# A change to a kernel

A Trainium2 kernel in raw Bass. Each change is traced through the code before it is run; then its result is given, and at the end why.

## The inputs

From the reference program:

~~~python
D_MODEL = 2048
BATCH = 1
SEQ = 256
DEPTH = 1
DEC_BATCH = 8
DEC_SEQ = 1
PAST_LEN = 1024
PAGE_SIZE = 128
N_ATTN_HEADS = 16
HEAD_DIM = 64
ATTN_WIDTH = N_ATTN_HEADS * HEAD_DIM
MOBA_BLOCK = 256
MOBA_TOPK = 3
Q_SWEEP = 16
D_INNER = D_MODEL
SSM_HEADDIM = 64
N_SSM_HEADS = D_INNER // SSM_HEADDIM
N_SSM_GROUPS = 8
D_STATE = 128
CONV_WIDTH = 4
CONV_DIM = D_INNER + 2 * N_SSM_GROUPS * D_STATE
SSD_CHUNK = 128
D_FF = -(-8 * D_MODEL // (3 * 256)) * 256
EPS = 1e-6
IN_PROJ_DIM = 3 * ATTN_WIDTH + D_INNER + CONV_DIM + N_SSM_HEADS + 2 * D_MODEL
kernel_name = "moba_mamba2_gated_parallel_decoder_step"
_drawn_inputs = setup_inputs
def setup_inputs(seed: int = 0) -> dict:
    key = jax.random.key(seed)
    ks = jax.random.split(key, 28)
    f32 = jnp.float32
    n_pages = PAST_LEN // PAGE_SIZE
    n_used = DEC_BATCH * n_pages
    n_phys = n_used + (n_used + 3) // 4
    def nrm(k, shape, scale=1.0):
        return scale * jax.random.normal(k, shape, f32)
    def gain(k, n):
        return 1.0 + 0.05 * jax.random.normal(k, (DEPTH, n), f32)
    page_table = jax.random.permutation(ks[6], n_phys)[:n_used].reshape(DEC_BATCH, n_pages).astype(jnp.int32)
    dt0 = jnp.exp(jax.random.uniform(ks[11], (DEPTH, N_SSM_HEADS), f32, math.log(1e-3), math.log(1e-1)))
    dt_bias = dt0 + jnp.log(-jnp.expm1(-dt0))
    a_log = jnp.log(jax.random.uniform(ks[12], (DEPTH, N_SSM_HEADS), f32, 1.0, 16.0))
    return {
        "x_prompt": nrm(ks[0], (BATCH, SEQ, D_MODEL)),
        "x_sample": nrm(ks[1], (DEC_BATCH, DEC_SEQ, D_MODEL)),
        "cache_k": nrm(ks[2], (DEPTH, n_phys, PAGE_SIZE, N_ATTN_HEADS, HEAD_DIM)),
        "cache_v": nrm(ks[3], (DEPTH, n_phys, PAGE_SIZE, N_ATTN_HEADS, HEAD_DIM)),
        "state_conv": nrm(ks[4], (DEPTH, DEC_BATCH, CONV_WIDTH - 1, CONV_DIM)),
        "state_ssm": nrm(ks[5], (DEPTH, DEC_BATCH, N_SSM_HEADS, SSM_HEADDIM, D_STATE), 0.3),
        "page_table": page_table,
        "norm_mix_pre": gain(ks[7], D_MODEL),
        "w_in": nrm(ks[8], (DEPTH, D_MODEL, IN_PROJ_DIM), D_MODEL ** -0.5),
        "conv_w": nrm(ks[9], (DEPTH, CONV_WIDTH, CONV_DIM), CONV_WIDTH ** -0.5),
        "conv_b": nrm(ks[10], (DEPTH, CONV_DIM), 0.01),
        "dt_bias": dt_bias,
        "a_log": a_log,
        "d_skip": 1.0 + 0.05 * jax.random.normal(ks[13], (DEPTH, N_SSM_HEADS), f32),
        "ssm_norm": gain(ks[14], D_INNER),
        "w_attn_out": nrm(ks[15], (DEPTH, ATTN_WIDTH, D_MODEL), ATTN_WIDTH ** -0.5),
        "w_ssm_out": nrm(ks[16], (DEPTH, D_INNER, D_MODEL), D_INNER ** -0.5),
        "w_out": nrm(ks[17], (DEPTH, D_MODEL, D_MODEL), D_MODEL ** -0.5),
        "norm_mix_post": gain(ks[18], D_MODEL),
        "norm_ffn_pre": gain(ks[19], D_MODEL),
        "w_gate": nrm(ks[20], (DEPTH, D_MODEL, D_FF), D_MODEL ** -0.5),
        "w_up": nrm(ks[21], (DEPTH, D_MODEL, D_FF), D_MODEL ** -0.5),
        "w_down": nrm(ks[22], (DEPTH, D_FF, D_MODEL), D_FF ** -0.5),
        "norm_ffn_post": gain(ks[23], D_MODEL),
    }
def setup_inputs(seed=0):
    import zlib
    import numpy as np
    out = dict(_drawn_inputs(seed))
    spreads = {}
    factors = {'conv_b': 3.569}
    for name, (base, spread) in spreads.items():
        noise = np.random.default_rng([zlib.crc32(name.encode()), seed]).standard_normal(out[name].shape)
        drawn = base * np.exp(spread * noise) if base else spread * noise
        out[name] = __import__('jax').numpy.asarray(drawn.astype(out[name].dtype))
    for name, factor in factors.items():
        out[name] = (out[name] * factor).astype(out[name].dtype)
    return out
~~~

## The kernel

This version passes the check below. Parts that the changes do not touch are left out, as marked.

~~~python
import concourse.bass as bass
from concourse import mybir
from contextlib import ExitStack
fp32 = mybir.dt.float32
f32r = mybir.dt.float32r
i32 = mybir.dt.int32
ALU = mybir.AluOpType
ACT = mybir.ActivationFunctionType
AX = mybir.AxisListType
P = 128
D = 2048
KT = D // P
TP = 256
NB = 8
T = TP + NB
HEADS = 16
HD = 64
AW = HEADS * HD
AT = AW // P
SH = 32
NG = 8
NST = 128
XT = 16
CT = XT + 2 * NG
FF = 5632
FT = FF // P
PAST = 1024
PG = 128
NPG = PAST // PG
# ... lines 30 to 35 left out
KG = 8
# ... lines 37 to 40 left out
def bass_hybrid_decoder_layer(nc, a, o):
    ctx = ExitStack()
    with ctx:
        def sem(name):
            return ctx.enter_context(nc.semaphore(name))
        base = (nc.sbuf_base + 63) // 64 * 64
        room = [base]
        def keep(name, shape, dt=fp32):
            n = 4
            for s in shape[1:]:
                n *= s
            t = nc.alloc_sbuf_tensor_at(name, shape, dt, offset=room[0])
            room[0] += (n + 63) // 64 * 64
            return t
        raw = keep("raw", [P, LOADS, KG, 256])
        w_lo = nc.alloc_sbuf_tensor_at("w_lo", [P, LOADS, KG, 256], f32r, offset=base)
        w_hi = keep("w_hi", [P, RING, KG, P], f32r)
        ident = keep("ident", [P, P])
        ones = keep("ones", [P, P])
# ... lines 60 to 67 stand in the diff
        conv_k = keep("conv_k", [P, 4, CT])
        conv_bias = keep("conv_bias", [P, CT])
# ... lines 70 to 80 left out
        def at(name, shape, dt, offset):
            n = 4
            for s in shape[1:]:
                n *= s
            assert arena + offset + n <= room_end, (name, arena + offset + n - room_end)
            return nc.alloc_sbuf_tensor_at(name, shape, dt, offset=arena + offset)
        K = 1024
        TB = T * 4
# ... lines 89 to 91 left out
        attn = at("attn", [P, AT, T], fp32, A0)
        U0 = A0 + AT * TB
        u = at("u", [P, KT, T], fp32, U0)
        kT = at("kT", [P, AT, T], fp32, U0)
        vT = at("vT", [P, AT, T], fp32, U0 + AT * TB)
        R0 = U0 + KT * TB
# ... lines 98 to 101 left out
        dec = at("dec", [P, 2, 512], fp32, R1)
        cexp = at("cexp", [P, 512], fp32, R1 + 4 * K)
        xdt = at("xdt", [P, 2, 256], fp32, R1 + 6 * K)
# ... lines 105 to 107 left out
        hT0 = at("hT0", [P, 256], fp32, R1 + 12 * K)
# ... lines 109 to 112 left out
        kv = at("kv", [P, 4, AW], fp32, V0)
        S0 = V0 + 16 * K
        sc_flat = at("sc_flat", [P, (NPG + 1) * P + HEADS], fp32, S0)
        sc = sc_flat[:, 0:(NPG + 1) * P].rearrange("p (g b h) -> p g b h", b=NB, h=HEADS)
        sc_end = sc_flat[:, (NPG + 1) * P:(NPG + 1) * P + HEADS]
        T0 = S0 + (NPG + 1) * P * 4 + 64
        st = at("st", [P, 3, 4, P], fp32, T0)
# ... lines 120 to 126 stand in the diff
        acum = at("acum", [P, 2, SH], fp32, J1 + 512)
        nacum = at("nacum", [P, 2, SH], fp32, J1 + 768)
# ... lines 129 to 131 left out
        xdts = at("xdts", [P, XT, NB], fp32, J1 + 2432)
        ysam = at("ysam", [P, XT, NB], fp32, J1 + 2944)
# ... lines 134 to 140 stand in the diff
        cst_v = at("cst_v", [7 * XT, P], fp32, U0 + 40 * K + 512)
        dsk = at("dsk", [P, SH], fp32, U0 + 41 * K)
        cneg = at("cneg", [P, P], fp32, U0 + 41 * K + 512)
        ctok = at("ctok", [24, CONVC], fp32, V0)
# ... lines 145 to 158 stand in the diff
        u_sq = at("u_sq", [P, 4, T], fp32, R0 + (KT + 4) * TB)
        a_hi = at("a_hi", [P, AT, T], f32r, U0)
# ... lines 161 to 177 left out
        gemm_ps = [ctx.enter_context(nc.psum_tensor(f"gemm{n}", [P, 512], fp32)) for n in range(4)]
        side = [ctx.enter_context(nc.psum_tensor(f"side{n}", [P, 512], fp32)) for n in range(4)]
        q_row = nc.dram_tensor("q_row", [NB, AW], fp32, kind="Internal").ap()
        bc_row = nc.dram_tensor("bc_row", [4, 4 * NB, P], fp32, kind="Internal").ap()
# ... lines 182 to 247 left out
        ROWS = [evac_at(at_pair["q", 3]) + 1, evac_at(at_pair["k", 1]) + 1, evac_at(at_pair["k", 3]) + 1,
                evac_at(at_pair["v", 1]) + 1, evac_at(at_pair["v", 3]) + 1]
        DT = evac_at(at_pair["dt", 0])
        ATT = ROWS[4] + 3
# ... lines 252 to 258 stand in the diff
        V_AT = [VG[w] + 2 * g for w in range(4) for g in range(NPG)]
        names = (
            "hi_done lo_done mm_done rows_in vecs_in pages_in state_in cs_out consts_made cst_t rows_cp "
            "x_sum2 x_sd x_rs x_half0 x_half1 x_tr h_hi h_lo cst_tr cst_cp row_tr row_cp k_out v_out q_put own_put "
            "dt_act dt_dve dt_tr dt_tok dt_sum dt_ac dt_de ex_mm ex_cp spre_done conv_st conv_tanh xbc_done "
# ... lines 264 to 270 stand in the diff
         x_sum2, x_sd, x_rs, x_half0, x_half1, x_tr, h_hi, h_lo, cst_tr, cst_cp, row_tr, row_cp, k_out, v_out, q_put,
         own_put, dt_act, dt_dve, dt_tr, dt_tok, dt_sum, dt_ac, dt_de, ex_mm, ex_cp, spre_done, conv_st,
         conv_tanh, xbc_done, ct_tr, ct_cp, s_mm, s_max, s_exp, s_rcp, s_norm, pt_mm, pt_cp, pv_mm, attn_cp,
# ... lines 274 to 285 stand in the diff
        st_in = [sem(f"st_in{s}") for s in range(3)]
        st_out = [sem(f"st_out{s}") for s in range(3)]
        MASKS = 16
        def wait(eng, s, v):
            if v > 0:
                eng.wait_ge(s, v)
# ... lines 292 to 294 left out
        def all_freed(eng, kind, i):
            p = at_pair[kind, i]
            for x in (p, p - 1):
                eng.wait_ge(free_out[x % 2], freed(x))
# ... lines 299 to 308 left out
        def by_head(x):
            return x.rearrange("p (h d) -> p h d", d=HD)
# ... lines 311 to 321 left out
        def conv_ready(eng, t):
            eng.wait_ge(xbc_done, conv_nth[t] + 1)
        def bc_tile(w, g):
            return bct[:, g // 2 % 2, 2 * w + g % 2, :]
        def u_psum(g):
# ... lines 327 to 334 stand in the diff
            if j == 3:
# ... lines 336 to 345 left out
        def _(sp):
# ... lines 347 to 349 left out
            def weights(n):
# ... lines 351 to 353 left out
                src = pr.w[kg * KG * P:(kg * KG + kts) * P, pr.col:pr.col + P * pr.halves]
# ... lines 355 to 358 left out
                sp.dma_start(raw[:, s, 0:kts, 0:P * pr.halves], src.rearrange("(k p) n -> p k n", p=P))\
# ... lines 360 to 382 stand in the diff
                return sp.value_load(pages[0:1, NPG * b + g:NPG * b + g + 1], min_val=0,
                                     max_val=a["cache_k"].shape[1] - 1)
            def key_loads(b):
                for m in range(NB * NPG):
# ... lines 387 to 393 left out
                    if g == 0:
                        wait(sp, k_mul, NPG * (n - 1) + 1)
                        sp.dma_start(qb[:, n % 2, :], q_row[n, :].partition_broadcast(P)).then_inc(qb_in, 16)
                    src = kc[bass.ds(page_of(n, g), 1)].rearrange("g p n -> p (g n)")
                    wait(sp, k_red, m - 3)
                    sp.dma_start(page_slot(m), src).then_inc(kv_in[m % 4], 16)
            def value_loads(b):
                for m in range(4 * NPG):
# ... lines 402 to 417 stand in the diff
                return x[n, r * 512:(r + 1) * 512, :].rearrange("(t p) n -> p t n", p=P)
# ... lines 419 to 444 left out
            def gate_rows(b):
# ... lines 446 to 451 left out
                if b == UN[0] + 2:
                    sp.wait_ge(y_mm, NG)
                    sp.wait_ge(fin_mm, NG)
                    sp.wait_ge(y_done, NG)
                    sp.wait_ge(xbc_done, CT)
                    for i in range(8):
# ... lines 458 to 469 stand in the diff
                    for c in range(2):
# ... lines 471 to 511 left out
                sp.wait_ge(st_out[s], 16 * len(range(s, 4 * NB, 3)))
# ... lines 513 to 520 stand in the diff
        def _(gp):
# ... lines 522 to 525 left out
            def drained(ins):
                made[1] += 1
                then(gp, ins, gp_self, made[1])
            made_one(gp.memset(ident[:, :], 0.0))
            made_one(gp.affine_select(out=ident[:, :], in_=ident[:, :], compare_op=ALU.not_equal, fill=1.0, base=0,
                                      pattern=[[-1, P]], channel_multiplier=1))
# ... lines 532 to 539 left out
            gp.dma_start(o["conv_sample"][0, :, 0:2, :], a["state_conv"][0, :, 1:3, :]).then_inc(cs_out, 16)
            drained(gp.affine_select(out=upper[:, :], in_=ones[:, :], compare_op=ALU.is_ge, fill=0.0, base=0,
                                     pattern=[[1, P]], channel_multiplier=-1))
            drained(gp.memset(cneg[:, :], 0.0))
            drained(gp.affine_select(out=cneg[:, :], in_=cneg[:, :], compare_op=ALU.is_ge, fill=NEGF, base=0,
# ... lines 545 to 560 stand in the diff
                drained(gp.tensor_copy(dskip[rows, :], dsk[rows, h:SH:2]))
# ... lines 562 to 570 left out
            def keys(b):
# ... lines 572 to 602 left out
        def _(act):
            def func(out, in_, f=ACT.Copy, **kw):
                return nc.scalar.activation(out, in_, f, **kw)
            self_count = [0]
            def drained(ins):
                self_count[0] += 1
                then(act, ins, act_self, self_count[0])
# ... lines 610 to 644 left out
            def x_first(b):
# ... lines 646 to 649 left out
                if 0 <= n < 8:
                    act.wait_ge(cst_tr, n + 1)
                    src = side[n % 4][:, 0:4 * 3 * NB].rearrange("p (t b w) -> p t b w", t=4, w=3)
                    func(state_t[:, 4 * n:4 * n + 4], src).then_inc(cst_cp, 1)
                if b == 5:
                    act.wait_ge(gp_self, MASKS)
                    func(ident_r[:, :], ident[:, :])
                    drained(func(later_r[:, :], cneg[:, :]))
# ... lines 658 to 672 stand in the diff
                    p = at_pair["dt", 0]
# ... lines 674 to 771 left out
            def softmax(b):
# ... lines 773 to 785 stand in the diff
                    if d == 0:
                        act.wait_ge(fin_mm, NG)
                        act.wait_ge(u_done, 2 * g + 2)
                        act.wait_ge(us_done, g // 2 + 1)
                        wait(act, un_mm, g - 1)
                        for n in range(2):
                            func(u_sq[:, 2 * (g % 2) + n, :], u[:, 2 * g + n, :], ACT.Square).then_inc(un_sq, 1)
                    if d == 3:
                        act.wait_ge(un_mm, g + 1)
                        wait(act, un_mul, 2 * (g - 3))
                        func(un[:, g % 4, :], u_psum(g), ACT.Sqrt, bias=eps[:, 0:1], scale=1.0 / 256).then_inc(un_sd, 1)
                if B_SO <= b < B_SO + 3:
                    n = b - B_SO
                    act.wait_ge(mm_done, B_SO)
                    for t in range((0, 8, 12)[n], (8, 12, 16)[n]):
# ... lines 801 to 811 stand in the diff
                    act.wait_ge(u_lo, KT)
                    for k in range(AT):
                        func(a_hi[:, k, :], attn[:, k, :]).then_inc(a_hi_done, 1)
# ... lines 815 to 847 left out
            def evac(pr, i, p):
                par = p % 2
                for n in range(pr.halves):
# ... lines 851 to 853 left out
                    if pr.kind in ("q", "k", "v"):
                        dst = {"q": attn, "k": kT, "v": vT}[pr.kind]
# ... lines 856 to 858 left out
                    elif pr.kind == "gs":
                        act.wait_ge(spre_done, 1)
                        wait(act, gs_out[i % 2], 16 * (i // 2))
                        func(gst[:, t % 4, :], ps[:, 0:T], ACT.Tanh, scale=0.5).then_inc(free_out[par], 1)
                    elif pr.kind == "ga":
                        func(gate_a[:, t, :], ps[:, 0:T], ACT.Tanh, scale=0.5).then_inc(free_out[par], 1)
                    elif pr.kind in ("x", "b", "c"):
                        t = conv_tile(pr.kind, i, n)
# ... lines 867 to 873 stand in the diff
                        wait(act, u_done, t - 1)
                        func(sq[:, n, :], ps[:, 0:T], ACT.Tanh, scale=0.5).then_inc(z_tanh, 1)
                    elif pr.kind in ("o", "dn"):
                        base = 0 if pr.kind == "o" else KT
                        wait(act, tk_tr, base + t - 1)
# ... lines 879 to 898 left out
            def side_work(b):
# ... lines 900 to 903 left out
                conv_tanh_of(b)
# ... lines 905 to 911 stand in the diff
                rows_of(b, B_O, 8, 0)
# ... lines 913 to 916 left out
        def _(dve):
            v = nc.vector
            self_count = [0]
            def drained(ins):
                self_count[0] += 1
                then(dve, ins, dve_self, self_count[0])
# ... lines 923 to 926 left out
            def mul(out, x, y):
                return v.tensor_tensor(out, x, y, ALU.mult)
# ... lines 929 to 965 left out
            def time_steps(b):
# ... lines 967 to 976 left out
                if b == DT + 13:
# ... lines 978 to 980 left out
                    v.tensor_tensor(dend[:, :, :].rearrange("p c h -> p (c h)"), side[3][:, P + 2 * SH:P + 4 * SH],
# ... lines 982 to 997 stand in the diff
                    d = b - ATT - 5 * i
# ... lines 999 to 1087 left out
            def softmax(b):
# ... lines 1089 to 1116 left out
                if b == SEL + 10:
                    dve.wait_ge(max_mm, 1)
                    v.tensor_tensor(scp, scp, side[3][:, 0:P].unsqueeze(1).to_broadcast(every), ALU.subtract)\
                        .then_inc(p_sub, 1)
                if b == SEL + 12:
                    dve.wait_ge(p_exp, 1)
                    v.tensor_reduce(out=m_w[:, 8, :], in_=scp.rearrange("p g x -> p x g"), axis=AX.X, op=ALU.add)\
                        .then_inc(p_sum, 1)
# ... lines 1125 to 1137 stand in the diff
                        r, n, s = m // NB, m % NB, m % 3
                        dve.wait_ge(stx_done, m + 1)
# ... lines 1140 to 1303 left out
        def _(pe):
            mm = nc.tensor.matmul
            def turn(out, in_):
                k = in_.shape[0]
                if in_.shape[-1] == P:
                    return nc.tensor.transpose(out, in_, ident[0:k, 0:k])
                return mm(out, in_, ident[0:k, 0:k], start=True, stop=True)
# ... lines 1311 to 1374 left out
            def token_rows(b):
# ... lines 1376 to 1395 stand in the diff
                    pe.wait_ge(dt_dve, 3)
# ... lines 1397 to 1418 left out
            def attention(b):
# ... lines 1420 to 1433 stand in the diff
                            ins.then_inc(s_mm, 1)
                    if d == 7:
                        wait(pe, attn_cp, 2 * i)
                        for x in range(2):
                            pe.wait_ge(s_norm, 2 * i + x + 1)
                            for m in range(3):
                                ins = turn(side[2 + x][:, m * P:(m + 1) * P],
                                           att_s[:, 2 * (i % 2) + x, m * P:(m + 1) * P])
# ... lines 1442 to 1455 stand in the diff
                    d = b - SSD[g]
                    j = g // 2
                    if d in (0, 4):
                        c = d // 4
                        if c == 0:
                            pe.wait_ge(attn_cp, 2 * AT)
# ... lines 1462 to 1487 left out
                    if d == 1:
# ... lines 1489 to 1493 left out
                        for h in range(4):
                            ins = mm(side[0][:, h * P:(h + 1) * P], ident_r[:, :], later_r[:, :], start=False, stop=True,
                                     skip_group_check=True)
                        ins.then_inc(r0_mm, 1)
                    if d == 8:
# ... lines 1499 to 1506 left out
                        mm(side[2][:, 256:512], btok[:, 0, :], xw1[:, 0, :], start=True, stop=True).then_inc(cb_mm, 1)
                    if d == 10:
                        pe.wait_ge(m_done, g + 1)
# ... lines 1510 to 1523 stand in the diff
                            mm(out, xw[:, cols], btok[:, 0, :], start=True, stop=False)
                            ins = mm(out, xw1[:, 1, cols], btok[:, 1, :], start=False, stop=True)
                        ins.then_inc(fin_mm, 1)
            def softmax(b):
                if b in (SEL, SEL + 3):
                    n = (b - SEL) // 3
                    pe.wait_ge(attn_cp, 2 * AT)
                    if n == 0:
                        pe.wait_ge(k_red, NB * NPG)
                        pe.wait_ge(own_put, 1)
                    wait(pe, max_dve, n)
                    mm(side[3][:, :], ones[:, :], sc[:, 4 * n:4 * n + 4].rearrange("p g b h -> p (g b h)"),
                       start=True, stop=True).then_inc(sel_mm, 1)
# ... lines 1537 to 1542 stand in the diff
                if b == SEL + 13:
                    pe.wait_ge(p_sum, 1)
                    mm(side[3][:, 0:P], ones[:, :], m_w[:, 8, :], start=True, stop=True).then_inc(p_mm, 1)
            def values(b):
                for m in range(4 * NPG):
# ... lines 1548 to 1574 stand in the diff
                for g in range(NG):
                    if b == UN[g] + 1:
                        pe.wait_ge(y_done, NG)
                        pe.wait_ge(fin_cp, NG)
                        wait(pe, un_sd, g - 2)
                        for n in range(2):
                            pe.wait_ge(un_sq, 2 * g + n + 1)
# ... lines 1582 to 1601 stand in the diff
                    pe.wait_ge(free_out[par], freed(p) - 1 + n)
                    for c in range(3):
                        rows = P if c < 2 else NB
                        ins = mm(side[3][0:rows, 2 * c:2 * c + 2], sq[:, n, c * P:c * P + rows], ones[:, 0:2],
                                 start=(t == 0 and c == 0), stop=(t == KT - 1), skip_group_check=True)
                    ins.then_inc(tk_sum, 1)
# ... lines 1608 to 1673 left out
~~~

## The check

Each version is built for the chip and then run in the instruction-level simulator with its race detector on. The run must end, and the outputs must be finite and agree with the reference within bounds. A version can fail by a data race, a semaphore race, a deadlock, NaN or inf, wrong values, a read of memory that it has not written, or a refusal by the build. The simulator fills memory that was never written with NaN and refuses most reads of bytes that still belong to an earlier tile.

## Change 1, to the kernel above

~~~diff
--- before.py
+++ after.py
@@ -60,8 +60,8 @@
         upper = keep("upper", [P, P])
         ident_r = keep("ident_r", [P, P], f32r)
         later_r = keep("later_r", [P, P], f32r)
-        dmask = keep("dmask", [P, NB])
-        hmask = keep("hmask", [P, HEADS])
+        dmask = keep("dmask", [P, 64])
+        hmask = keep("hmask", [P, 8])
         bsel = keep("bsel", [P, 4])
         eps = keep("eps", [P, 1])
         gains = keep("gains", [P, 5, KT])
@@ -120,7 +120,7 @@
         stx = at("stx", [P, 4, P], fp32, T0 + 6 * K)
         bc = at("bc", [P, 2, 4, P], fp32, T0 + 8 * K)
         J0 = T0 + 12 * K
-        tails = at("tails", [P, CT, 3 + NB], fp32, J0)
+        tails = at("tails", [P, 3 + NB, CT], fp32, J0)
         spre = at("spre", [P, CT, NB], fp32, J0 + CT * 44)
         J1 = J0 + CT * 44 + K
         dtok = at("dtok", [P, 2, 2, SH], fp32, J1)
@@ -134,7 +134,9 @@
         zs = at("zs", [P, XT, NB], fp32, J1 + 3456)
         bcs = at("bcs", [P, 4 * NB], fp32, J1 + 3968)
         bcrow = at("bcrow", [4 * NB, P], fp32, J1 + 4096)
-        own_v = at("own_v", [NB, 512], fp32, J1 + 4608)
+        vs = at("vs", [P, AT, NB], fp32, J1 + 4608)
+        own_t = at("own_t", [P, AT, NB], fp32, J1 + 4864)
+        own_p = at("own_p", [64, 2], fp32, J1 + 5120)
         xtok = at("xtok", [P, 3, D], fp32, U0)
         junk = at("junk", [P, 2, D], fp32, U0 + 24 * K)
         cst_w = at("cst_w", [P, P], fp32, U0 + 40 * K)
@@ -145,14 +147,16 @@
         state_t = at("state_t", [P, CT, NB, 3], fp32, T0)
         sp_w = at("sp_w", [P, 3, CT, NB], fp32, T0 + 3 * K)
         dt_w = at("dt_w", [SH, 6, T], fp32, T0 + 6 * K)
-        stok = at("stok", [NB, 3, AW], fp32, R0)
+        srow = at("srow", [64, 3, P], fp32, R0)
+        qk = at("qk", [64, P], fp32, R0 + 3 * 512)
+        own_s = at("own_s", [64, 2], fp32, R0 + 4 * 512)
         vtok = at("vtok", [P, 2, AW], fp32, R1)
         att_s = at("att_s", [P, 4, 3 * P], fp32, G0 + 8 * K)
         att_pt = at("att_pt", [P, 2, 3 * P], fp32, R1 + 11 * K)
         qb = at("qb", [P, 2, AW], fp32, G0)
         ktok = at("ktok", [P, 2, AW], fp32, G0 + 8 * K)
         m_w = at("m_w", [P, 10, P], fp32, G0 + 8 * K)
-        crow = at("crow", [3 + NB, 2, 512], fp32, T0 + 8 * K)
+        crow = at("crow", [P, 3, P], fp32, T0 + 8 * K)
         gst = at("gst", [P, 4, T], fp32, T0)
         gate_s = at("gate_s", [P, KT, T], fp32, R0)
         un = at("un", [P, 4, T], fp32, R0 + KT * TB)
@@ -252,7 +256,7 @@
         SSD = [104, 116, 127, 138, 149, 160, 171, 182]
         SEL = 134
         CT_AT = 214
-        VG = [150 + 22 * w for w in range(4)]
+        VG = [152 + 22 * w for w in range(4)]
         UN = [193, 195, 197, 199, 201, 203, 205, 207]
         STATE = [118 + 11 * m // 4 for m in range(4 * NB)]
         K_AT = [26 + int(K_PACE * m) for m in range(NB * NPG)]
@@ -264,7 +268,7 @@
             "ct_tr ct_cp s_mm s_max s_exp s_rcp s_norm pt_mm pt_cp pv_mm attn_cp gs_back r1_mm r0_mm "
             "tr_mm mk_mm cb_mm y_mm fin_mm cx_exp e_done bt_cp ht_cp fin_cp xdt_done m_done y_done xw_done fin_out "
             "bcs_cp bc_tr bc_cp bc_out sx_mul stx_done st_sum z_tanh u_done qb_in k_mul k_red sel_mm max_dve max_tr "
-            "max_mm p_sub p_exp p_sum p_mm p_done v_mm vm_done vs_mm v_cp own_in us_done un_sq un_mm un_sd un_mul u_hi u_lo "
+            "max_mm p_sub p_exp p_sum p_mm p_done v_mm vm_done vs_mm v_cp own_mm own_done us_done un_sq un_mm un_sd un_mul u_hi u_lo "
             "a_hi_done a_lo_done ao_sum ao_hi ao_lo tk_sum tk_tr tk_cp0 tk_cp1 tk_sd m_x1 x1_back x1_out x1_in r2_sd "
             "r2_diag r2_mm ff_tanh ff_prod ff_hi ff_lo yo_done y_out dve_self act_self gp_self").split()
         (hi_done, lo_done, mm_done, rows_in, vecs_in, pages_in, state_in, cs_out, consts_made, cst_t, rows_cp,
@@ -274,12 +278,12 @@
          gs_back, r1_mm, r0_mm, tr_mm, mk_mm, cb_mm, y_mm, fin_mm, cx_exp, e_done, bt_cp, ht_cp, fin_cp,
          xdt_done, m_done, y_done, xw_done, fin_out, bcs_cp, bc_tr, bc_cp, bc_out, sx_mul, stx_done, st_sum, z_tanh,
          u_done, qb_in, k_mul, k_red, sel_mm, max_dve, max_tr, max_mm, p_sub, p_exp, p_sum, p_mm, p_done, v_mm, vm_done,
-         vs_mm, v_cp, own_in, us_done, un_sq, un_mm, un_sd, un_mul, u_hi, u_lo, a_hi_done, a_lo_done, ao_sum, ao_hi, ao_lo, tk_sum,
+         vs_mm, v_cp, own_mm, own_done, us_done, un_sq, un_mm, un_sd, un_mul, u_hi, u_lo, a_hi_done, a_lo_done, ao_sum, ao_hi, ao_lo, tk_sum,
          tk_tr, tk_cp0, tk_cp1, tk_sd, m_x1, x1_back, x1_out, x1_in, r2_sd, r2_diag, r2_mm, ff_tanh, ff_prod, ff_hi,
          ff_lo, yo_done, y_out, dve_self, act_self, gp_self) = [sem(n) for n in names]
         free_out = [sem(f"free_out{n}") for n in range(2)]
         gs_out = [sem(f"gs_out{n}") for n in range(2)]
-        ct_out = [sem(f"ct_out{n}") for n in range(2)]
+        ct_out = sem("ct_out")
         loaded = [sem(f"loaded{s}") for s in range(LOADS)]
         x_in = [sem(f"x_in{c}") for c in range(3)]
         kv_in = [sem(f"kv_in{s}") for s in range(4)]
@@ -327,8 +331,7 @@
             return side[g % 3][:, 0:T]
         def page_slot(i):
             return kv[:, i % 4, :]
-        def half_pages(i):
-            return kv[:, 2 * (i % 2):2 * (i % 2) + 2, :].rearrange("p s (u n) -> p (s u) n", n=512)
+        ROW_CP = [1, 3, 6, 8, 11]
         y_order = [(0, 0), (0, 1), (1, 0), (1, 1), (0, 2), (1, 2), (2, 2), (2, 0), (2, 1), (3, 2), (3, 0), (3, 1)]
         def f_part(j, c):
             cols = slice(j * 512, (j + 1) * 512)
@@ -360,23 +363,17 @@
                     .then_inc(loaded[s], 16)
             def row_stores(b):
                 if b == ROWS[0] + 5:
-                    sp.wait_ge(row_cp, 2)
-                    sp.dma_start(q_row, stok[:, 0, :]).then_inc(q_put, 16)
+                    sp.wait_ge(row_cp, ROW_CP[0])
+                    sp.dma_start(q_row.rearrange("b (t d) -> (b t) d", d=P), srow[:, 0, :]).then_inc(q_put, 16)
                 for w, (name, t, put) in enumerate((("k", ktok, k_out), ("v", vtok, v_out))):
                     if b == ROWS[2 + 2 * w] + 5:
-                        sp.wait_ge(row_cp, 2 + 6 * (w + 1))
+                        sp.wait_ge(row_cp, ROW_CP[2 + 2 * w])
                         for c in range(2):
                             rows = slice(c * P, (c + 1) * P)
                             dst = o[name + "_prompt"][0, 0, rows].rearrange("s h d -> s (h d)")
                             sp.dma_start(dst, t[:, c, :]).then_inc(put, 16)
-                        dst = o[name + "_sample"][0, :, 0].rearrange("b h d -> b (h d)")
-                        sp.dma_start(dst, stok[:, 1 + w, :]).then_inc(put, 16)
-                for half in range(2):
-                    if b == (ROWS[4] + 9, VG[1] + 18)[half]:
-                        sp.wait_ge(v_out, 48)
-                        wait(sp, v_mm, 16 * half)
-                        rows = o["v_sample"][0, :, 0].rearrange("b h d -> b (h d)")[:, half * 512:(half + 1) * 512]
-                        sp.dma_start(own_v[:, :], rows).then_inc(own_in, 16)
+                        dst = o[name + "_sample"][0, :, 0].rearrange("b (t h) d -> (b t) (h d)", h=2)
+                        sp.dma_start(dst, srow[:, 1 + w, :]).then_inc(put, 16)
             kc = a["cache_k"][0].rearrange("g s h d -> g s (h d)")
             vc = a["cache_v"][0].rearrange("g s h d -> g s (h d)")
             def page_of(b, g):
@@ -402,16 +399,14 @@
                     if b != V_AT[m] - 4:
                         continue
                     w, g = m // NPG, m % NPG
-                    half, quad = w // 2, w % 2
                     if m == 0:
                         sp.wait_ge(k_red, NB * NPG)
                     wait(sp, v_mm, m - 1)
                     if g < 2:
                         wait(sp, vs_mm, w)
-                    for e in range(4):
-                        src = vc[bass.ds(page_of(4 * quad + e, g), 1), :, half * 512:(half + 1) * 512]
-                        sp.dma_start(half_pages(m)[:, e, :], src.rearrange("g p n -> p (g n)"))\
-                            .then_inc(kv_in[m % 2], 16)
+                    for e in range(2):
+                        src = vc[bass.ds(page_of(2 * w + e, g), 1)].rearrange("g p n -> p (g n)")
+                        sp.dma_start(page_slot(2 * m + e), src).then_inc(kv_in[m % 2], 16)
             hs = a["state_ssm"][0].rearrange("b h p n -> b (h p) n")
             ho = o["ssm_sample"][0].rearrange("b h p n -> b (h p) n")
             def state_rows(x, n, r):
@@ -458,12 +453,14 @@
                         sp.dma_start(gate_s[:, 2 * i:2 * i + 2, :].rearrange("p n t -> p (n t)"), gs_row[i])\
                             .then_inc(gs_back, 16)
             def tail_stores(b):
-                for n in range(8):
-                    if b == CT_AT + 2 * n + 5:
-                        sp.wait_ge(ct_cp, n + 1)
-                        cols = slice(n * 512, (n + 1) * 512)
-                        sp.dma_start(o["conv_prompt"][0, 0][:, cols], crow[0:3, n % 2, :]).then_inc(ct_out[n % 2], 16)
-                        sp.dma_start(o["conv_sample"][0, :, 2, cols], crow[3:3 + NB, n % 2, :]).then_inc(ct_out[n % 2], 16)
+                if b == CT_AT + 5:
+                    sp.wait_ge(ct_cp, 3)
+                    dst = o["conv_prompt"][0, 0].rearrange("w (t d) -> (w t) d", d=P)
+                    sp.dma_start(dst, crow[0:3 * CT, 0, :]).then_inc(ct_out, 16)
+                    for n in range(NB):
+                        dst = o["conv_sample"][0, n, 2].rearrange("(t d) -> t d", d=P)
+                        rows = slice(n % 4 * CT, (n % 4 + 1) * CT)
+                        sp.dma_start(dst, crow[rows, 1 + n // 4, :]).then_inc(ct_out, 16)
             def x_again(b):
                 if b == B_O + 8:
                     sp.wait_ge(ao_lo, KT)
@@ -513,8 +510,7 @@
             sp.wait_ge(k_out, 48)
             sp.wait_ge(v_out, 48)
             sp.wait_ge(fin_out, 16 * NG)
-            for n in range(2):
-                sp.wait_ge(ct_out[n], 16 * 8)
+            sp.wait_ge(ct_out, 16 * 9)
             sp.wait_ge(y_out, 16 * 12)
             sp.wait_ge(cs_out, 16)
         @block.gpsimd
@@ -545,16 +541,16 @@
                                      pattern=[[1, P]], channel_multiplier=-1))
             drained(gp.memset(dmask[:, :], 0.0))
             drained(gp.affine_select(out=dmask[:, :], in_=dmask[:, :], compare_op=ALU.is_equal, fill=NEG, base=0,
-                                     pattern=[[-1, NB]], channel_multiplier=1))
+                                     pattern=[[-1, 64]], channel_multiplier=1))
             drained(gp.memset(bsel[:, :], 1.0))
             for sign, off in ((1, 0), (-1, 31)):
                 drained(gp.affine_select(out=bsel[:, :], in_=bsel[:, :], compare_op=ALU.is_ge, fill=0.0, base=off,
                                          pattern=[[-sign * 32, 4]], channel_multiplier=sign))
             drained(gp.memset(hmask[:, :], 0.0))
             drained(gp.memset(sc_end[:, :], 0.0))
-            for e in range(4):
+            for off in (0, 32, 72, 104):
                 drained(gp.affine_select(out=hmask[:, :], in_=hmask[:, :], compare_op=ALU.not_equal, fill=1.0,
-                                         base=-32 * e, pattern=[[-1, HEADS]], channel_multiplier=1))
+                                         base=-off, pattern=[[-1, 8]], channel_multiplier=1))
             gp.wait_ge(vecs_in, 48)
             for h in range(2):
                 rows = slice(h * HD, (h + 1) * HD)
@@ -658,15 +654,17 @@
             def token_rows(b):
                 if b == ROWS[0] + 3:
                     act.wait_ge(row_tr, 1)
-                    for n in range(2):
-                        func(stok[:, 0, n * 512:(n + 1) * 512], side[n][0:NB, :]).then_inc(row_cp, 1)
+                    func(srow[:, 0, :], side[0][0:64, 0:P]).then_inc(row_cp, 1)
                 for m in range(1, 5):
                     if b == ROWS[m] + 3:
                         act.wait_ge(row_tr, m + 1)
                         t, cols = (ktok, vtok)[m // 3], slice((m - 1) % 2 * 512, (m - 1) % 2 * 512 + 512)
                         for c in range(2):
                             func(t[:, c, cols], side[c][:, :]).then_inc(row_cp, 1)
-                        func(stok[:, 1 + m // 3, cols], side[2][0:NB, :]).then_inc(row_cp, 1)
+                        if m == 4:
+                            func(vs[:, :, :], vT[:, :, TP:T])
+                        if m % 2 == 0:
+                            func(srow[:, m // 2, :], side[2][0:64, 0:P]).then_inc(row_cp, 1)
             def time_steps(b):
                 if b == DT + 2:
                     act.wait_ge(vecs_in, 48)
@@ -773,13 +771,6 @@
                 if b == SEL + 11:
                     act.wait_ge(p_sub, 1)
                     func(sc[:, :, :, :], sc[:, :, :, :], ACT.Exp, scale=SCALE).then_inc(p_exp, 1)
-            def values(b):
-                for w in range(4):
-                    if b == VG[w] + 20:
-                        half, quad = w // 2, w % 2
-                        act.wait_ge(vs_mm, w + 1)
-                        dst = attn[:, 4 * half:4 * half + 4, TP + 4 * quad:TP + 4 * quad + 4]
-                        func(dst, side[3][:, 0:16].rearrange("p (k b) -> p k b", b=4)).then_inc(v_cp, 1)
             def u_norm(b):
                 for g in range(NG):
                     d = b - UN[g]
@@ -801,11 +792,11 @@
                         act.wait_ge(un_mul, t + 1)
                         func(x_hi[:, t, :], u[:, t, :]).then_inc(u_hi, 1)
             def conv_tails(b):
-                for n in range(8):
-                    if b == CT_AT + 2 * n + 3:
+                if b == CT_AT + 3:
+                    for n in range(3):
                         act.wait_ge(ct_tr, n + 1)
-                        wait(act, ct_out[n % 2], 32 * (n // 2))
-                        func(crow[:, n % 2, :], side[n % 2][0:3 + NB, :]).then_inc(ct_cp, 1)
+                        rows = P if n else 3 * CT
+                        func(crow[0:rows, n, :], side[n][0:rows, 0:P]).then_inc(ct_cp, 1)
             def attn_halves(b):
                 if b == B_AO - 2:
                     act.wait_ge(v_cp, 4)
@@ -867,7 +858,7 @@
                         act.wait_ge(v_out, 48)
                         act.wait_ge(own_put, 1)
                         wait(act, xbc_done, conv_nth[t] - 1)
-                        func(tails[:, t, :], ps[:, TP - 3:T])
+                        func(tails[:, :, t], ps[:, TP - 3:T])
                         func(conv_out[:, n, 0:TP], ps[:, 0:TP], ACT.Identity, scale=conv_k[:, 3, t:t + 1],
                              bias=conv_bias[:, t:t + 1]).then_inc(conv_st, 1)
                     elif pr.kind == "z":
@@ -905,7 +896,6 @@
                 ssd(b)
                 states(b)
                 softmax(b)
-                values(b)
                 u_norm(b)
                 conv_tails(b)
                 attn_halves(b)
@@ -982,16 +972,14 @@
                                     acum[:, :, :].rearrange("p c h -> p (c h)"), ALU.subtract).then_inc(dt_ac, 1)
             def own_scores(b):
                 if b == ROWS[2] + 6:
-                    dve.wait_ge(row_cp, 8)
+                    dve.wait_ge(row_cp, ROW_CP[2])
                     dve.wait_ge(gp_self, MASKS)
-                    dve.wait_ge(q_put, 16)
-                    qk = stok[:, 0, :]
-                    drained(mul(qk, qk, stok[:, 1, :]))
-                    drained(v.tensor_reduce(out=bcrow[0:NB, 0:HEADS], in_=qk.rearrange("p (h d) -> p h d", d=HD),
+                    own = sc_flat[:, NPG * P:(NPG + 1) * P].rearrange("p (q e) -> p q e", e=2)
+                    drained(mul(qk[:, :], srow[:, 0, :], srow[:, 1, :]))
+                    drained(v.tensor_reduce(out=own_s[:, :], in_=qk[:, :].rearrange("p (e d) -> p e d", d=HD),
                                             axis=AX.X, op=ALU.add))
-                    drained(v.tensor_copy(sc[:, NPG], dmask[:, :].unsqueeze(2).to_broadcast([P, NB, HEADS])))
-                    v.tensor_tensor(sc[0:NB, NPG], sc[0:NB, NPG],
-                                    bcrow[0:NB, 0:HEADS].unsqueeze(1).to_broadcast([NB, NB, HEADS]), ALU.add)\
+                    drained(v.tensor_copy(own, dmask[:, :].unsqueeze(2).to_broadcast([P, 64, 2])))
+                    v.tensor_tensor(own[0:64], own[0:64], own_s[:, :].unsqueeze(1).to_broadcast([64, 64, 2]), ALU.add)\
                         .then_inc(own_put, 1)
             def attention(b):
                 for i in range(AT):
@@ -1125,13 +1113,27 @@
                 if b == SEL + 14:
                     dve.wait_ge(p_mm, 1)
                     drained(v.reciprocal(m_w[:, 9, :], side[3][:, 0:P]))
-                    mul(scp, scp, m_w[:, 9, :].unsqueeze(1).to_broadcast(every)).then_inc(p_done, 1)
+                    drained(mul(scp, scp, m_w[:, 9, :].unsqueeze(1).to_broadcast(every)))
+                    own = sc_flat[0:64, NPG * P:(NPG + 1) * P].rearrange("p (q e) -> p e q", e=2)
+                    v.tensor_reduce(out=own_p[:, :], in_=own, axis=AX.X, op=ALU.add).then_inc(p_done, 1)
+                if b == SEL + 17:
+                    dve.wait_ge(own_mm, 1)
+                    mul(own_t[:, :, :], vs[:, :, :], side[3][:, 0:64].rearrange("p (b t) -> p t b", t=AT))\
+                        .then_inc(own_done, 1)
             def values(b):
                 for w in range(4):
                     if b == VG[w] + 16:
                         dve.wait_ge(v_mm, NPG * (w + 1))
-                        own = hmask[:, 8 * (w // 2):8 * (w // 2) + 8].unsqueeze(2).to_broadcast([P, 8, HD])
-                        mul(by_head(half_pages(1)[:, 0, :]), by_head(side[3][:, :]), own).then_inc(vm_done, 1)
+                        own = hmask[:, :].unsqueeze(2).to_broadcast([P, 8, HD])
+                        mul(by_head(kv[:, 2, 0:512]), by_head(side[3][:, :]), own).then_inc(vm_done, 1)
+                    if b == VG[w] + 20:
+                        dve.wait_ge(vs_mm, w + 1)
+                        for h in range(2):
+                            bs = slice(2 * w, 2 * w + 2)
+                            ts = slice(4 * h, 4 * h + 4)
+                            part = side[3][:, 0:16].rearrange("p (k q) -> p k q", q=4)[:, :, 2 * h:2 * h + 2]
+                            ins = v.tensor_tensor(attn[:, ts, TP + 2 * w:TP + 2 * w + 2], part, own_t[:, ts, bs], ALU.add)
+                        ins.then_inc(v_cp, 1)
             def states(b):
                 for m in range(4 * NB):
                     if b == STATE[m] + 1:
@@ -1376,20 +1378,19 @@
                 if b == ROWS[0]:
                     all_freed(pe, "q", 3)
                     pe.wait_ge(cst_cp, 8)
-                    for t in range(8):
-                        ins = turn(side[t // 4][0:NB, t % 4 * P:(t % 4 + 1) * P], attn[:, t, TP:T])
-                    ins.then_inc(row_tr, 1)
+                    turn(side[0][0:64, 0:P], attn[:, :, TP:T].rearrange("p t b -> p b t")).then_inc(row_tr, 1)
                 for m in range(1, 5):
                     if b == ROWS[m]:
                         all_freed(pe, "kv"[m // 3], (1, 3)[(m - 1) % 2])
-                        pe.wait_ge(row_cp, 3 * m - 1)
+                        pe.wait_ge(row_cp, ROW_CP[m - 1])
                         src = (kT, vT)[m // 3]
                         for k in range(4):
                             t = 4 * ((m - 1) % 2) + k
                             cols = slice(k * P, (k + 1) * P)
                             for c in range(2):
-                                turn(side[c][:, cols], src[:, t, c * P:(c + 1) * P])
-                            ins = turn(side[2][0:NB, cols], src[:, t, TP:T])
+                                ins = turn(side[c][:, cols], src[:, t, c * P:(c + 1) * P])
+                        if m % 2 == 0:
+                            ins = turn(side[2][0:64, 0:P], src[:, :, TP:T].rearrange("p t b -> p b t"))
                         ins.then_inc(row_tr, 1)
             def time_steps(b):
                 if b == DT + 7:
@@ -1420,14 +1421,17 @@
                 for i in range(AT):
                     d = b - ATT - 5 * i
                     if d == 0:
-                        pe.wait_ge(row_cp, 14)
+                        pe.wait_ge(row_cp, ROW_CP[4])
                         pe.wait_ge(ex_cp, 1)
                         pe.wait_ge(act_self, 2)
+                        wait(pe, s_exp, 2 * i)
+                        heads = [[y[x * HD:(x + 1) * HD, i, :] for y in (attn, kT)] for x in range(2)]
+                        for x, (q, keys) in enumerate(heads):
+                            mm(side[x][:, 0:P], q[:, 0:P], keys[:, 0:P], start=True, stop=False, skip_group_check=True)
+                        for x, (q, keys) in enumerate(heads):
+                            mm(side[x][:, P:3 * P], q[:, P:TP], keys[:, 0:TP], start=False, stop=False,
+                               skip_group_check=True)
                         for x in range(2):
-                            wait(pe, s_exp, 2 * i - 1 + x)
-                            q, k = (z[x * HD:(x + 1) * HD, i, :] for z in (attn, kT))
-                            mm(side[x][:, 0:P], q[:, 0:P], k[:, 0:P], start=True, stop=False, skip_group_check=True)
-                            mm(side[x][:, P:3 * P], q[:, P:TP], k[:, 0:TP], start=False, stop=False, skip_group_check=True)
                             for cols in (slice(0, P), slice(2 * P, 3 * P)):
                                 ins = mm(side[x][:, cols], later_r[:, :], ident_r[:, :], start=False, stop=True,
                                          skip_group_check=True)
@@ -1442,14 +1446,13 @@
                             ins.then_inc(pt_mm, 1)
                     if d == 10:
                         pe.wait_ge(pt_cp, 2 * i + 2)
-                        for x in range(2):
-                            rows = slice(x * HD, (x + 1) * HD)
-                            heads = slice(i * P + x * HD, i * P + (x + 1) * HD)
-                            for n in range(2):
-                                out = side[2 + n][rows, 3 * P:4 * P]
-                                mm(out, vtok[:, 0, heads], att_pt[:, x, n * P:(n + 1) * P], start=True, stop=(n == 0))
-                                if n:
-                                    ins = mm(out, vtok[:, 1, heads], att_pt[:, x, 2 * P:3 * P], start=False, stop=True)
+                        heads = [(slice(x * HD, (x + 1) * HD), slice(i * P + x * HD, i * P + (x + 1) * HD))
+                                 for x in range(2)]
+                        for n in range(2):
+                            for c in range(n + 1):
+                                for x, (rows, cols) in enumerate(heads):
+                                    ins = mm(side[2 + n][rows, 3 * P:4 * P], vtok[:, c, cols],
+                                             att_pt[:, x, (n + c) * P:(n + c + 1) * P], start=(c == 0), stop=(c == n))
                         ins.then_inc(pv_mm, 1)
             def ssd(b):
                 for g in range(NG):
@@ -1510,14 +1513,16 @@
                         pe.wait_ge(ht_cp, g + 1)
                         pe.wait_ge(xw_done, 3 * g + 3)
                         for c in range(2):
-                            for h in range(4):
-                                col = h // 2 * 256 + c * P
-                                out = side[0][(h % 2) * HD:(h % 2 + 1) * HD, col:col + P]
-                                ins = mm(out, xdt[:, c, h * HD:(h + 1) * HD], dec[:, c, h * P:(h + 1) * P],
-                                         start=True, stop=(c == 0))
-                                if c:
-                                    ins = mm(out, hT0[:, h * HD:(h + 1) * HD], cexp[:, h * P:(h + 1) * P],
-                                             start=False, stop=True)
+                            for t in range(2):
+                                cols = slice(t * 256 + c * P, t * 256 + (c + 1) * P)
+                                for h in (2 * t, 2 * t + 1):
+                                    rows = slice(h % 2 * HD, (h % 2 + 1) * HD)
+                                    ins = mm(side[0][rows, cols], xdt[:, c, h * HD:(h + 1) * HD],
+                                             dec[:, c, h * P:(h + 1) * P], start=True, stop=(c == 0))
+                                for h in (2 * t, 2 * t + 1) if c else ():
+                                    rows = slice(h % 2 * HD, (h % 2 + 1) * HD)
+                                    ins = mm(side[0][rows, cols], hT0[:, h * HD:(h + 1) * HD],
+                                             cexp[:, h * P:(h + 1) * P], start=False, stop=True)
                         ins.then_inc(y_mm, 1)
                         for t in range(2):
                             out, cols = side[1][:, t * P:(t + 1) * P], slice(t * P, (t + 1) * P)
@@ -1537,6 +1542,12 @@
                 if b == SEL + 7:
                     pe.wait_ge(max_dve, 3)
                     turn(side[3][:, 0:P], m_w[:, 5, :]).then_inc(max_tr, 1)
+                if b == SEL + 15:
+                    pe.wait_ge(p_done, 1)
+                    for e in range(2):
+                        ins = mm(side[3][e * HD:(e + 1) * HD, 0:64], own_p[:, e:e + 1].to_broadcast([64, HD]),
+                                 ident[0:64, 0:64], start=True, stop=True)
+                    ins.then_inc(own_mm, 1)
                 if b == SEL + 9:
                     pe.wait_ge(max_dve, 5)
                     mm(side[3][:, 0:P], ones[:, :], m_w[:, 7, :], start=True, stop=True).then_inc(max_mm, 1)
@@ -1548,27 +1559,22 @@
                     if b != V_AT[m]:
                         continue
                     w, g = m // NPG, m % NPG
-                    half, quad = w // 2, w % 2
                     if g == 0:
-                        pe.wait_ge(p_done, 1)
-                        pe.wait_ge(own_in, 16 * (half + 1))
+                        pe.wait_ge(own_done, 1)
                         wait(pe, v_cp, w)
-                    pe.wait_ge(kv_in[m % 2], 256 + 64 * (m // 2 + 1))
-                    for e in range(4):
-                        out = side[3][32 * e:32 * e + 32, :]
-                        first_col = (g * NB + 4 * quad + e) * HEADS
-                        ins = mm(out, sc_flat[:, first_col:first_col + 32], half_pages(m)[:, e, :],
-                                 start=(g == 0), stop=False, skip_group_check=True)
-                        if g == NPG - 1:
-                            first_col = (NPG * NB + 4 * quad + e) * HEADS
-                            ins = mm(out, sc_flat[0:NB, first_col:first_col + 32], own_v[:, :],
-                                     start=False, stop=True, skip_group_check=True)
+                    pe.wait_ge(kv_in[m % 2], 256 + 32 * (m // 2 + 1))
+                    for n in range(4):
+                        e, half = n % 2, n // 2
+                        first_col = (g * NB + 2 * w + e) * HEADS
+                        ins = mm(side[3][32 * n:32 * n + 32, :], sc_flat[:, first_col:first_col + 32],
+                                 page_slot(2 * m + e)[:, half * 512:(half + 1) * 512],
+                                 start=(g == 0), stop=(g == NPG - 1), skip_group_check=True)
                     ins.then_inc(v_mm, 1)
                 for w in range(4):
                     if b == VG[w] + 18:
                         pe.wait_ge(vm_done, w + 1)
                         for k in range(4):
-                            ins = mm(side[3][:, 4 * k:4 * k + 4], half_pages(1)[:, 0, k * P:(k + 1) * P], bsel[:, :],
+                            ins = mm(side[3][:, 4 * k:4 * k + 4], kv[:, 2, k * P:(k + 1) * P], bsel[:, :],
                                      start=True, stop=True)
                         ins.then_inc(vs_mm, 1)
             def u_norm(b):
@@ -1582,20 +1588,18 @@
                             ins = mm(u_psum(g), ones[:, :], u_sq[:, 2 * (g % 2) + n, :], start=(n == 0), stop=(n == 1))
                         ins.then_inc(un_mm, 1)
             def conv_tails(b):
-                for n in range(8):
-                    if b == CT_AT + 2 * n:
-                        pe.wait_ge(un_sd, NG)
-                        pe.wait_ge(xbc_done, CT)
-                        wait(pe, ct_cp, n - 1)
-                        for k in range(4):
-                            ins = turn(side[n % 2][0:3 + NB, k * P:(k + 1) * P], tails[:, 4 * n + k, :])
-                        ins.then_inc(ct_tr, 1)
+                if b == CT_AT:
+                    pe.wait_ge(un_sd, NG)
+                    pe.wait_ge(xbc_done, CT)
+                    for n, (r0, r1) in enumerate(((0, 3), (3, 7), (7, 11))):
+                        turn(side[n][0:(r1 - r0) * CT, 0:P], tails[:, r0:r1, :].rearrange("p w t -> p (w t)"))\
+                            .then_inc(ct_tr, 1)
             def token_sums(pr, i, p):
                 if pr.kind not in ("o", "dn"):
                     return
                 base, par = 0 if pr.kind == "o" else KT, p % 2
                 if i == 0 and base == 0:
-                    pe.wait_ge(ct_cp, 8)
+                    pe.wait_ge(ct_cp, 3)
                     pe.wait_ge(v_cp, 4)
                 for n in range(2):
                     t = 2 * i + n
~~~

### Trace

1. Hunks in order.
 - `dmask` [P,64] and `hmask` [P,8] are resized. `tails` is re-laid as [P,11,CT].
 - `own_v` gives way to `vs`, `own_t`, `own_p`. `stok` gives way to `srow`, `qk`, `own_s`. `crow` becomes [P,3,P].
 - `VG` starts at 152. `own_mm` and `own_done` replace `own_in`. `ct_out` is one semaphore. `ROW_CP` is new.
 - SP: q/k/v row stores, value loads of two whole pages per step, and tail stores change.
 - GpSimd: mask patterns change.
 - ACT: row copies and tails change; `values` is removed.
 - DVE: own scores change, the own-value product is added, and DVE now writes `attn` and counts `v_cp`.
 - PE: row transposes, score/PV/y order, `own_mm`, values, and tails change.

2. SBUF places. `bcrow` takes J1+4096..4608. `vs` takes 4608..4864, `own_t` 4864..5120, `own_p` 5120..5128. The old `own_v` reached 6656, so the new tiles stay inside it. `srow` is 1536 bytes, `qk` ends at R0+2048 and `own_s` at 2056; the old `stok` held 12288. `crow` falls from 4096 to 1536 bytes. `keep` grows by 192 bytes (`dmask` 64 to 256, `hmask` still 64). The full total cannot be formed, and the growth is small.

3. Does `row_cp` match `ROW_CP = [1, 3, 6, 8, 11]`? m=0 gives 1; m=1 adds 2 (3); m=2 adds 3 (6); m=3 adds 2 (8); m=4 adds 3 (11). They match. `vs` has no increment of its own, but it precedes the `srow` copy on ACT's FIFO queue. PE waits for 11 before attention, and DVE's read comes after `own_mm`, far behind that. Its source `vT` is complete, because ACT waits for `row_tr` 5, which PE raises after `all_freed` for v 3.

4. Row transposes. `attn[:, :, TP:T].rearrange("p t b -> p b t")` has shape [128,8,8], so `turn` takes the plain matmul: stationary size 64, moving operand `ident` [128,128], output `side[0][0:64, 0:P]`. Row b*8+t agrees with `"b (t d) -> (b t) d"`. The multi-step stationary operand keeps partitions in dim 0. The sample k and v stores use the same rows. `k_out` and `v_out` each still reach 48 from three DMAs.

5. Own scores. `own_s[p, e]` belongs to b=p//8 and head 2*(p%8)+e. Column q*2+e of page NPG is b*16+head, which fits `sc`. `dmask` keeps 0 only at p==q, so partition p holds its own score and NEG elsewhere. Each dependent DVE step but the last is `drained`, and the last carries `own_put`.
 The removed `dve.wait_ge(q_put, 16)` prompts a question: can `srow[:, 0]` be overwritten while the q store reads it? DVE now writes `qk`, a separate tile. Later R0 writers wait on `v_out` 48. SP issues those v stores in program order after the key loads begin, whose first `qb` load reads `q_row`. Its `q_put` wait is in left-out lines, but that read needed it before the change as well. No printed line makes an overwrite.

6. Softmax tail. `mul(scp, ...)` is now drained, then `own_p` sums over q; off-diagonals are exponentials of NEG. `p_done` sits on that reduce. PE at SEL+15 waits for `p_done`, and the product with `ident[0:64, 0:64]` gives column q = `own_p[q, e]` on partitions e*64..e*64+63. DVE at SEL+17 waits for `own_mm`, reads "p (b t) -> p t b" and multiplies by `vs`. Block 151 precedes `VG[0]` = 152, where PE waits for `own_done` before overwriting `side[3]`. That handoff is ordered.

7. Values. For m=0, slots 0,1; m=1, slots 2,3; m=2, slots 0,1 again after `v_mm` 1. `kv_in[m % 2]` starts at 256 and each m adds 32, so m=0 waits 288, m=16 waits 544, m=31 waits 768. One step per parity is outstanding, so no mixed counts. The masked product goes to `kv[:, 2, 0:512]` after `v_mm` 8(w+1); the next load there, g=1 of the next window, waits for `vs_mm` w+1.
 Rows 32n..: n = e + 2*half; hmask offsets 0, 32, 72, 104 select heads 0..7 for half 0 and 8..15 for half 1. The widest read is w=3, e=1, g=7: columns 1008..1039, all written. `bsel` column n gives q = 2h+e, so `part` is [P,4,2] and agrees with `attn[:, ts, TP+2w:...]` and `own_t[:, ts, bs]`.

8. `v_cp` is now a DVE count, one per window, on the second of two in-order writes. PE's g==0 wait still finds w, and ACT's `v_cp` 4 before `a_hi` and `token_sums` still find 4. The last is at block 238. By tile counts, the input projection gives about 210 blocks and the SSM output 32 more, placing `B_AO - 2` near 240; the left-out lines hold the exact value. Slots therefore do not cross on that estimate.

9. Tails. Column w*32+t of the flattened slices gives rows 0..95 for the three prompt taps, then 128 and 128 for eight samples. Stores read `crow[0:96, 0]` and rows `n % 4 * 32` of slot `1 + n // 4`. `ct_out` gets 9*16 and is waited at 144. `side[2]` is a new bank here; `un_sd` NG means ACT has read every `u_psum`. Old `crow` covered the same `bc` bytes, so the ordering against `bc` was already needed at the same blocks.
 `dt_w` runs 192 bytes into J0. Now every conv tile writes there instead of tiles 0..4. The writer first waits for `v_out` 48 and `own_put`; the rest of the `dt_w` accesses lie in left-out lines.

10. Reordered matmuls. Scores: the two row tiles write `side[0]` and `side[1]`, different banks, so the row-tile collision that the Trainium skill describes under PSUM does not arise; the single `s_exp` 2i wait is the stricter old one. PV, n=1: x=0 starts rows 0..63, x=1 starts rows 64..127, then both accumulate in one bank. Does the second start wipe the first? The PSUM page clears bank × written quadrants only, so quadrants 2,3 leave 0,1 alone. The y groups do the same, two per t. These omit `skip_group_check`, which the values matmuls carry; a check blind to partitions would refuse them. The printed lines do not show such a check.

11. Forecast. No certain fault was met. The riskiest new accesses are the interleaved open groups, closed by their disjoint quadrants; next is `own_t`, closed by `own_mm` and `own_done`. A build refusal of those groups is the main residual risk, so a pass is expected.

Verdict before the run: it passes the check (chance of passing: 70 in 100).

### Result

The version was refused by the build.

~~~text
AssertionError: matmul: the stationary operand (lhsT) lowers to [[2112, 128], [1, 8], [264, 8]], which must be a [K, M] pattern with exactly one free dimension (got 3 dims including the partition dim); slice or rearrange lhsT so its free dims merge (the compiler back end: "RHS AP can only have one free dimension")
  line 310, in drive: side_work(b)
  line 1641, in side_work: token_rows(b)
  line 1381, in token_rows: turn(side[0][0:64, 0:P], attn[:, :, TP:T].rearrange("p t b -> p b t")).then_inc(row_tr, 1)
  line 1312, in turn: return mm(out, in_, ident[0:k, 0:k], start=True, stop=True)
~~~

## Trying a fix

The message refuses the `ROWS[0]` matmul: its stationary operand lowers to `[[2112, 128], [1, 8], [264, 8]]`. The row of `attn` is AT * T = 8 * 264 = 2112 elements; after `"p t b -> p b t"` b steps 1 and t steps 264. b's step of 1 is not 8 * 264, so the two free dims cannot merge, and neither would the order t, b, where 264 is not 8 * 1. The change's three `turn` calls on `[:, :, TP:T]` set this off; `kT` and `vT` have the same shape and would be refused next. A repair needs the 64 columns contiguous, b outermost. Separate matmuls per b would start outputs at partitions 8, 24 and so on, which are no tile positions. ACT, which evacuates these tiles, can pack them into a small tile that PE awaits.

~~~diff
--- before.py
+++ after.py
@@ -151,4 +151,5 @@
         qk = at("qk", [64, P], fp32, R0 + 3 * 512)
         own_s = at("own_s", [64, 2], fp32, R0 + 4 * 512)
+        scol = at("scol", [P, 3, 64], fp32, R0 + 5 * 512)
         vtok = at("vtok", [P, 2, AW], fp32, R1)
         att_s = at("att_s", [P, 4, 3 * P], fp32, G0 + 8 * K)
@@ -285,4 +286,5 @@
         gs_out = [sem(f"gs_out{n}") for n in range(2)]
         ct_out = sem("ct_out")
+        col_cp = sem("col_cp")
         loaded = [sem(f"loaded{s}") for s in range(LOADS)]
         x_in = [sem(f"x_in{c}") for c in range(3)]
@@ -653,4 +655,9 @@
                     drained(func(later_r[:, :], cneg[:, :]))
             def token_rows(b):
+                for j, (kind, src) in enumerate((("q", attn), ("k", kT), ("v", vT))):
+                    if b == ROWS[2 * j]:
+                        all_freed(act, kind, 3)
+                        func(scol[:, j, :].rearrange("p (b t) -> p b t", t=AT),
+                             src[:, :, TP:T].rearrange("p t b -> p b t")).then_inc(col_cp, 1)
                 if b == ROWS[0] + 3:
                     act.wait_ge(row_tr, 1)
@@ -1379,5 +1386,6 @@
                     all_freed(pe, "q", 3)
                     pe.wait_ge(cst_cp, 8)
-                    turn(side[0][0:64, 0:P], attn[:, :, TP:T].rearrange("p t b -> p b t")).then_inc(row_tr, 1)
+                    pe.wait_ge(col_cp, 1)
+                    turn(side[0][0:64, 0:P], scol[:, 0, :]).then_inc(row_tr, 1)
                 for m in range(1, 5):
                     if b == ROWS[m]:
@@ -1391,5 +1399,6 @@
                                 ins = turn(side[c][:, cols], src[:, t, c * P:(c + 1) * P])
                         if m % 2 == 0:
-                            ins = turn(side[2][0:64, 0:P], src[:, :, TP:T].rearrange("p t b -> p b t"))
+                            pe.wait_ge(col_cp, m // 2 + 1)
+                            ins = turn(side[2][0:64, 0:P], scol[:, m // 2, :])
                         ins.then_inc(row_tr, 1)
             def time_steps(b):
~~~

Each `scol[:, j, :]` is one run of 64 columns in row order b*8+t, so all three operands have one free dimension. `scol` ends at R0+3328, inside the former `stok` bytes, and each matrix has its own third. The new wait on ACT likely finds its evacuations one block behind; a wrong order there would deadlock. Other risks are the earlier write in R0, the broadcast `own_p` operand and the interleaved PSUM groups, which the refusal left untested. Chance of passing: 66 in 100.

The patched version passed the check.

The run confirms that packed operands build and that the whole version, with its broadcast `own_p` operand and interleaved PSUM groups, passes; it was not run on a chip. The patch cures the fault for the check and keeps the change, giving up 768 bytes per partition, one semaphore and three ACT copies. That ACT's evacuations stand one block earlier was a guess at left-out lines; no deadlock appeared. That the repair "needs the 64 columns contiguous" was stricter than the rule: one constant step between the columns would also make one free dimension.

## Why change 1 failed

The rule comes from the build's message: a plain matmul's stationary operand (not DoubleRow's) may have only one free dimension beside the partitions, once the free dims that can merge have merged. A last dimension of 8 rather than P sends `turn` to `mm(out, in_, ...)`, where `in_` is that operand. Before the change, `attn[:, t, TP:T]` and `src[:, t, TP:T]` were single runs of 8 columns, which protected these lines.

On a chip. The build refuses this version, so no program exists and nothing reaches a chip.

The trace in hindsight. Step 4 went wrong. It had the call, the shape [128,8,8] and the fall to plain matmul, then closed legality with "The multi-step stationary operand keeps partitions in dim 0." Where the partitions lie does not settle how many free dimensions the operand may have; that was assumed.

The other stationary operands printed in the diff offered a contrast: `tails[:, r0:r1, :]` flattens whole contiguous rows, and the `sc_flat` slices are single runs.

Steps 10 and 11 put the residual build risk on the interleaved PV and y groups. The patched version leaves those groups as they were and builds, so that fear was misplaced. The counts recomputed in steps 3 and 7 hold.

To carry over. When a change batches several matmuls or transposes by handing over a sliced, rearranged tile as the stationary operand, write out its step and count pairs and check that the free dimensions merge into one.
